# A change to a kernel

A Trainium2 kernel in raw Bass. Each change is traced through the code before it is run; then its result is given, and at the end why.

## The inputs

From the reference program:

~~~python
D_MODEL = 1024
BATCH = 1
SEQ = 256
DEPTH = 2
HEAD_DIM = 64
N_HEADS = D_MODEL // HEAD_DIM
SB_HEADS = N_HEADS // 2
NSA_HEADS = N_HEADS - SB_HEADS
NSA_KV_GROUPS = 2
FOX_HEADS = N_HEADS
CMP_LEN = 32
CMP_STRIDE = 16
SEL_LEN = 64
SEL_TOP = 16
WINDOW = 512
N_BRANCH = 3
Q_BLOCK = 128
ROPE_THETA = 500000.0
ROT_DIM = HEAD_DIM // 4
D_FF = 256 * ((8 * D_MODEL // 3 + 255) // 256)
CONV_WIDTH = 3
NORM_EPS = 1e-6
N_EVEN = (DEPTH + 1) // 2
N_ODD = DEPTH // 2
SB_W = SB_HEADS * HEAD_DIM
NSA_QW = NSA_HEADS * HEAD_DIM
NSA_KVW = NSA_KV_GROUPS * HEAD_DIM
EVEN_SPLITS = (SB_W, SB_W, SB_W, NSA_QW) + (NSA_KVW,) * 6 + (NSA_HEADS * N_BRANCH,)
EVEN_IN = sum(EVEN_SPLITS)
FOX_W = FOX_HEADS * HEAD_DIM
ODD_SPLITS = (FOX_W, FOX_W, FOX_W, FOX_HEADS)
ODD_IN = sum(ODD_SPLITS)
N_A_LAYERS = DEPTH // 2
N_B_LAYERS = DEPTH - N_A_LAYERS
D_FF_2 = 2816
A_HEADS = 8
A_KEY_DIM = 128
A_VAL_DIM = D_MODEL // A_HEADS
A_FORGET_DIM = A_HEADS * A_KEY_DIM
A_CHUNK = 64
B_GROUPS = 3
def setup_inputs(seed=0):
    out = dict(first_inputs(seed))
    for name, value in second_inputs(seed + 1).items():
        if name != "x":
            out[name + "_2"] = value
    return out
def setup_inputs(seed=0):
    import zlib
    import numpy as np
    out = dict(_drawn_inputs(seed))
    spreads = {}
    factors = {'ev_cmp_pos_k': 8.0, 'ffn_conv_b': 3.286, 'k_gain_2': 4.075, 'b_q_gain_2': 3.897}
    for name, (base, spread) in spreads.items():
        noise = np.random.default_rng([zlib.crc32(name.encode()), seed]).standard_normal(out[name].shape)
        drawn = base * np.exp(spread * noise) if base else spread * noise
        out[name] = jnp.asarray(drawn.astype(out[name].dtype))
    for name, factor in factors.items():
        out[name] = (out[name] * factor).astype(out[name].dtype)
    return out
~~~

## The kernel

This version passes the check below. Parts that the changes do not touch are left out, as marked.

~~~python
import math
from contextlib import ExitStack
import numpy as np
import concourse.bass as bass
from concourse import mybir
P = 128
T = 256
D = 1024
KT = D // P
DFF = 2816
CW = 256
NJ = DFF // CW
# ... lines 13 to 15 left out
DH = 64
N_CMP = 15
# ... lines 18 to 20 left out
U32 = mybir.dt.uint32
# ... lines 22 to 27 left out
GAIN_ROW = {"even": 0, "fox": 8, "conv0": 16, "conv1": 24, "final": 32, "kv": 40, "glu0": 48, "hgrn": 56,
            "glu1": 64, "glu2": 72, "dilated": 80, "glu3": 88}
ROW_OUT_GAIN, ROW_LB, ROW_KG, ROW_QG, VEC_ROWS = 96, 97, 113, 116, 119
CONV_ROWS = 4 * (DFF // P)
def constants():
    c = {}
    idx = np.arange(P)
# ... lines 35 to 52 left out
    c["causal"] = np.concatenate([np.zeros((P, P), np.float32), tri, tri], 1)
    st = (idx[:, None] < idx[None, :])
    one = np.ones((P, P), bool)
    keep = np.concatenate([st, one, st], 1)
    c["sb_negkeep"] = np.where(keep, -1.0, 0.0).astype(np.float32)
    c["sb_bias"] = np.where(keep, 0.0, NEG).astype(np.float32)
    c["suffix"] = (idx[:, None] >= idx[None, :]).astype(np.float32)
    tpos = (np.arange(2)[None, :, None] * P + idx[:, None, None])
# ... lines 61 to 71 stand in the diff
    sel[32 + np.arange(16), np.arange(16)] = -1.0
    c["selneg"] = sel
    c["dup16"] = (idx[None, :] == idx[:16, None] + 32 * (idx[None, :] >= 32)).astype(np.float32)
    u = np.arange(384)
    dist = 255 - u
    hot = np.zeros((32, 3, 384), np.float32)
    msk = np.zeros((16, 3, 384), np.float32)
# ... lines 79 to 101 left out
def build(nc, A, out, plan=PLAN):
    ctx = ExitStack()
    with ctx:
# ... lines 105 to 107 left out
        def sem(name):
            return ctx.enter_context(nc.semaphore(name))
# ... lines 110 to 113 left out
        xh = sb("xh", [P, KT, T], F32R)
        xl = sb("xl", [P, KT, T], F32R)
# ... lines 116 to 119 left out
        std_c, rs_c = sb("std_c", [P, 2]), sb("rs_c", [P, 2])
        vecs = sb("vecs", [P, VEC_ROWS])
        gain2 = sb("gain2", [P, KT])
        convv = sb("convv", [P, 2, CONV_ROWS])
        eps_c, one_c = sb("eps_c", [P, 1]), sb("one_c", [P, 1])
# ... lines 125 to 127 left out
        bank = [ctx.enter_context(nc.psum_tensor(f"bank{i}", [P, 512], F32)) for i in range(8)]
        arena_at = nc.sbuf_base
        arena = sb("arena", [P, ARENA])
        dk_r = nc.alloc_sbuf_tensor_at("dk_r", [P, 16, T], F32R, offset=arena_at)
        top = [0]
        def take(*shape, at=None):
            n = int(np.prod(shape))
            o = top[0] if at is None else at
            top[0] = o + n
            assert top[0] <= ARENA, top[0]
            v = arena[:, o:o + n]
            if len(shape) == 2:
                return v.rearrange("p (a b) -> p a b", a=shape[0])
            if len(shape) == 3:
                return v.rearrange("p (a b c) -> p a b c", a=shape[0], b=shape[1])
            return v
        layout = constants()[1]
        def block_consts(b):
            n = sum(w for _, w in layout[b].values())
            buf = take(n)
            return buf, {k: buf[:, o:o + w] for k, (o, w) in layout[b].items()}, sem(b + "_const_in")
        top[0] = 0
        DK, DV = take(24, T), take(2, 3 * D)
        F0 = top[0]
        vec_in = take(3, P)
        top[0] = ARENA - (8 + 6 + 1 + 1) * T
        sq, ssum, ssq, std_b = take(8, T), take(6, T), take(T), take(T)
        top[0] = F0
# ... lines 156 to 162 left out
        lo_ok = {"V": sem("lo_ok_v"), "P": sem("lo_ok_p")}
# ... lines 164 to 188 left out
        def cols(w, c0, n=CW):
            return ("cols", w, c0, n)
        W = {
            w: A[w] for w in ("ev_in", "ev_out", "od_in", "od_out", "hg_in", "hg_out", "kv", "dq", "do")
        }
        ffn_in, ffn_out = {}, {}
        for i, b in enumerate(("conv0", "conv1", "glu0", "glu1", "glu2", "glu3")):
            ffn_in[b], ffn_out[b] = A["ffn_in"][i], A["ffn_out"][i]
        streams = {
            "even": [cols("ev_in", CW * c) for c in (0, 2, 4, 8, 9, 10, 6, 7)] + [cols("ev_in", 2816, 24)]
            + [cols("ev_in", CW * c) for c in (1, 3, 5)]
# ... lines 200 to 206 stand in the diff
            + [cols("do", CW * c) for c in range(4)],
        }
        info = {}
        n_chunk = n_y = n_x = n_ff = n_st = n_xg = n_sq = 0
        def prep(block, y, after=None):
            nonlocal n_x, n_st, n_xg, n_sq
            r = {"y": y, "x0": n_x, "xg0": n_xg, "sq0": n_sq, "st": n_st, "kind": y if isinstance(y, str) else "add",
# ... lines 214 to 282 left out
        def hi_until(act, n):
            while done_hi[0] <= min(n, total_chunks - 1):
                split_hi(act, done_hi[0])
                done_hi[0] += 1
        def lo_until(dve, n):
            while done_lo[0] <= min(n, total_chunks - 1):
                if lo_by[done_lo[0]] == "V":
                    split_lo(dve, nc.vector, done_lo[0])
                done_lo[0] += 1
        def alpha(b):
            return 0.5 if b.startswith("glu") else 1.0
        before = {plan[i + 1] if i + 1 < len(plan) else "end": plan[i] for i in range(len(plan))}
# ... lines 295 to 302 left out
        class Soft:
            def __init__(self, units, ns, late, att, pt, nm, rr, copies, held=(), woven=False):
# ... lines 305 to 316 left out
                gates = sum(un.get("gate") is not None for un in units)
# ... lines 318 to 448 left out
                    rec_step(nc.vector.tensor_tensor(both[:, :, 2:4], both[:, :, 2:4], un["gate"], ALU.mult))
# ... lines 450 to 551 left out
        def pe_half(pe, n, B, mode, h, width=CW, first=None, tiles=None, acts=None, freed=False, ks=range(KT)):
# ... lines 553 to 574 left out
        def pe_chunk(pe, n, B, mode, width=CW, first=None, tiles=None, freed=False):
            for h in range(1 if mode == "fm" and width <= P else 2):
                pe_half(pe, n, B, mode, h, width, first, tiles, freed=freed)
        def pe_part_of(pe, n, B, h, ks, tiles, acts, order=tuple(range(KT))):
            if h == 0 and order[0] in ks:
                wait_split(pe, n)
                nc.tensor.matmul(B[:, :], zero16[:, :], zero16[:, :].unsqueeze(1).broadcast_to([1, 4, P]), start=True,
                                 stop=False, skip_group_check=True)
            wh, wl = slot(n, CW, hi), slot(n, CW, lo)
            e = slice(h * P, (h + 1) * P)
            for k in ks:
                tiles(k)
                last = product(B[:, h * T:(h + 1) * T], wh[:, k, e], wl[:, k, e], acts[0][:, k, :], acts[1][:, k, :],
                               False, k == order[-1], skip_group_check=True)
            if h == 1 and order[-1] in ks:
                last.then_inc(chunk_mul, 1)
        def pe_residual(pe, b, n0, tiles):
            for i in range(4):
                pe_chunk(pe, n0 + i, bank[4 + i], "fm", tiles=tiles if i == 0 else None, freed=i == 3)
        def first_xg(b):
            return info[b]["prep"]["xg0"]
        def ff_in(pe, j, par, n, F, first, it=None):
            if first is None:
                pe.wait_ge(ff_read, 2 * (F + j))
            for h in range(2):
                wait_split(pe, n + h, it)
                wh, wl = slot(n + h, of=hi), slot(n + h, of=lo)
                B = bank[2 * par + h]
# ... lines 603 to 645 left out
        def dve_ff_step(dve, b, j, par, F, first, conv, it=None):
# ... lines 647 to 698 left out
        def act_ff_step(act, b, j, par, F, first, conv, it=None):
# ... lines 700 to 709 left out
            else:
                layer, G = conv
                act.wait_ge(ff_conv, 3 * (G + j) + 3)
                for e in range(2):
                    last = nc.scalar.activation(ff_s[:, par, e, :], ff_c[:, par, e, :], ACT.Silu,
                                                bias=convv[:, layer, bass.ds(2 * j + (3 * (DFF // P) + e), 1)])
# ... lines 716 to 722 left out
        def ff_loop(eng, step, b, done, rescale=None):
# ... lines 724 to 741 left out
        def dve_prep(dve, b, scale):
# ... lines 743 to 750 left out
            for i in range(4):
                xs = x[:, 2 * i:2 * i + 2, :]
                if r["kind"] == "add":
                    kind, val = r["y"][i]
# ... lines 755 to 783 left out
            if b == FINAL:
# ... lines 785 to 787 left out
                nc.vector.tensor_tensor(fin_s[:, 4:6, :], fin_s[:, 0:2, :], fin_s[:, 2:4, :], ALU.add).then_inc(fin_dve, 1)
                dve.wait_ge(fin_dve, 2)
                nc.vector.tensor_tensor(fin_q, fin_s[:, 4, :], fin_s[:, 5, :], ALU.add).then_inc(fin_dve, 1)
            lo_until(dve, info[b]["c0"] + 3)
        def dve_rs(dve, b):
            st = info[b]["st"]
            dve.wait_ge(std_new, st)
            if b == FINAL:
                nc.vector.reciprocal(fin_rc, std_c[:, :])
                nc.vector.reciprocal(fin_rb, std_b[:, :]).then_inc(fin_dve, 1)
# ... lines 798 to 806 left out
                nc.vector.reciprocal(std_b[:, :], fin_vb).then_inc(fin_dve, 1)
                dve.wait_ge(fin_dve, 7)
                nc.vector.tensor_tensor(rs_c[:, :], std_c[:, :], fin_rc, ALU.mult)
                nc.vector.tensor_tensor(rs_b[:, :], std_b[:, :], fin_rb, ALU.mult).then_inc(rs_new, 1)
                dve.wait_ge(rs_new, st)
                return
            nc.vector.reciprocal(rs_c[:, :], std_c[:, :])
# ... lines 814 to 827 stand in the diff
            if r["kind"] == "regain" or outputs_in_xh(r):
                r["free0"] = n_free
                n_free += 3
        def act_prep(act, b):
            r = info[b]["prep"]
            if r["kind"] == "add" and r["y"][0][0] == "c":
                hi_until(act, r["y"][2][1] + 2 if b != "end" else total_chunks - 1)
# ... lines 835 to 838 left out
            by_tiles = r["kind"] == "regain" or outputs_in_xh(r)
            if info[b]["c0"] > 0 and not by_tiles:
                act.wait_ge(chunk_mul, info[b]["c0"] - 2)
            if b == plan[0]:
                hi_until(act, 0)
            for i in range(4):
                if r["kind"] != "regain":
                    act.wait_ge(x_new, r["x0"] + i + 1)
                if by_tiles:
                    act.wait_ge(*((xh_free, r["free0"] + i + 1) if i < 3 else (chunk_mul, info[b]["c0"])))
# ... lines 849 to 857 left out
            if b == FINAL:
                for t in range(KT):
                    nc.scalar.activation(fin_x2[:, t, :], x[:, t, :], ACT.Square,
                                         scale=vecs[:, GAIN_ROW["final"] + t:GAIN_ROW["final"] + t + 1]).then_inc(fin_act, 1)
# ... lines 862 to 869 left out
        def make_even():
            top[0] = 0
            top[0] = 16 * T
            out_h, out_l = dk_r[:, 0:8, :], dk_r[:, 8:16, :]
            SQ, SK, NQ = take(4, T), take(4, T), take(4, T)
# ... lines 875 to 877 left out
            KCV = take(2, T)
# ... lines 879 to 882 left out
            GT = take(2, 24)
# ... lines 884 to 902 left out
            consts, C, const_in = block_consts("even")
# ... lines 904 to 906 left out
            LK, AZ = take(4, 384), take(4, 384)
            pj_fm, pj_tm = sem("ev_fm"), sem("ev_tm")
# ... lines 909 to 923 left out
            gates = GT[:, :, :].rearrange("p t (e h b) -> p h e t b", e=2, b=3)
# ... lines 925 to 943 left out
            def sb_suffix(pe, grp):
                for i in range(4):
                    pe.wait_ge(lk_ok, 4 * grp + i + 1)
                    B, L = sb_bank(grp, i), LK[:, i, :]
# ... lines 948 to 1005 left out
            def halves(B):
                return B[:, :].rearrange("p (e t) -> p e t", e=2)
# ... lines 1008 to 1134 left out
            def out_part(pe, c, ks):
                for h in range(2):
                    if h == 0 and 0 in ks and c >= 2:
                        pe.wait_ge(*soft.at("o", c + 1))
                    pe_part_of(pe, n0 + 12 + c, bank[(3, 5, 6)[c]], h, ks, lambda k: pe.wait_ge(*of_tile(k)), (out_h, out_l),
                               tile_order)
# ... lines 1141 to 1332 left out
        def make_fox():
            top[0] = 0
            Q, KF, V = take(8, T), take(8, T), take(2, D)
# ... lines 1336 to 1378 left out
            def of_chunk(c):
                g, m = group_of(c)
                return (pj_tm, g + 1) if m == 2 else (pj_fm, 2 + 2 * g + m)
# ... lines 1382 to 1399 left out
            def out_part(c, h, ks):
                def run(pe):
                    if h == 0 and 0 in ks:
                        pe.wait_ge(*(of_chunk(12) if c == 0 else soft.at("masked", 16)))
                    pe_part_of(pe, n0 + 13 + c, bank[(3, 0, 1, 2)[c]], h, ks, lambda k: pe.wait_ge(*soft.at("o", k + 1)),
                               (out_h, out_l))
                return run
# ... lines 1407 to 1422 left out
            def pe_part(pe):
# ... lines 1424 to 1438 left out
            def dve_part(dve):
# ... lines 1440 to 1456 left out
                nc.vector.tensor_tensor(cum_r[32:48, :], bank[4][32:48, 0:T], cum_r[32:48, :].bitcast(F32),
                                        ALU.subtract).then_inc(cum_ok, 1)
                dve.wait_ge(const_in, 16)
                soft_dve(dve, soft)
            def act_part(act):
# ... lines 1462 to 1465 left out
                nc.scalar.activation(AB[0:16, :], AB[0:16, :], ACT.Exp, scale=-1.0).then_inc(f_abs, 1)
                act.wait_ge(f_abs, 2)
                nc.scalar.activation(AB[0:16, :], AB[0:16, :], ACT.Ln, bias=one_c[0:16, :]).then_inc(f_abs, 1)
                act.wait_ge(small_in, 16 * 3)
                nc.scalar.activation(sel_r[:, :], SEL_IN[:, :], ACT.Copy).then_inc(sel_ok, 1)
                act.wait_ge(rs_new, info["fox"]["st"])
# ... lines 1472 to 1474 left out
                nc.scalar.activation(cum_r[:, :], bank[4][:, 0:T], ACT.Copy).then_inc(cum_hi, 1)
                soft_act(act, soft)
            def act_ahead(act):
                act.dma_start(consts, A["consts_fox"]).then_inc(const_in, 16)
                act.dma_start(SEL_IN[:, :], A["selneg"]).then_inc(small_in, 16)
                act.dma_start(BF[0:16, :], A["b_f"]).then_inc(small_in, 16)
                act.dma_start(D16[0:16, :], A["dup16"]).then_inc(small_in, 16)
            assert top[0] <= F0
# ... lines 1483 to 1655 stand in the diff
                for c in range(4):
                    hi_until(act, n0 + c + 3)
                    act.wait_ge(pj_fm, c + 1)
# ... lines 1659 to 1716 stand in the diff
            s = {k: sem(f"{tag}_{k}") for k in ("lin", "sqr", "mean", "log", "rec", "done")}
            n0, st = info[tag]["c0"], info[tag]["st"]
            consts, C, const_in = block_c
            def mean(pe, c):
                if c == 0:
                    pe.wait_ge(const_in, 16)
                pe.wait_ge(s["sqr"], c + 1)
# ... lines 1724 to 1727 left out
            def pe_part(pe):
# ... lines 1729 to 1736 left out
            def dve_norm(dve, k):
                for k in (k, k + 1):
                    dve.wait_ge(s["rec"], k + 1)
                    d2 = dst[:, 2 * k:2 * k + 2, :]
                    nc.vector.scalar_tensor_tensor(d2, d2, gain(k // 4), tmp_r[k % 2], ALU.mult,
                                                   ALU.mult).then_inc(s["done"], 1)
            def dve_part(dve):
                rs2 = rs_b[:, :].unsqueeze(1).broadcast_to([P, 2, T])
                for c in range(12):
                    lo_until(dve, n0 + c + 2)
                    dve.wait_ge(chunk_mul, n0 + c + 1)
                    B = bank[c % 4][:, :].rearrange("p (e t) -> p e t", e=2)
# ... lines 1749 to 1764 left out
            def act_part(act):
# ... lines 1766 to 1777 left out
        def make_kv():
# ... lines 1779 to 1781 left out
            consts, C, const_in = block_consts("kv")
            n0 = info["kv"]["c0"]
            lin, sqr, mean_ok, log_ok, rec_ok, done = (sem("kv_" + k) for k in ("lin", "sqr", "mean", "log", "rec", "done"))
            small_in, rel_mm, rel_ok, v_ok = sem("kv_small_in"), sem("kv_rel_mm"), sem("kv_rel_ok"), sem("kv_v")
            def pe_part(pe):
# ... lines 1787 to 1821 left out
            def dve_part(dve):
                rs2 = rs_b[:, :].unsqueeze(1).broadcast_to([P, 2, T])
# ... lines 1824 to 1924 left out
            def take_out(dve, c, lows=True):
                if lows:
                    lo_until(dve, n0 + c + 2)
                dve.wait_ge(chunk_mul, n0 + c + 1)
                if c >= 6:
                    dve.wait_ge(*soft.at("qk", 3 * (2 * (c // 3) - 2)))
                d2, B, r2 = (turned_round(queries(c)),
                             *(v.rearrange("p e (a b) -> p e a b", a=2) for v in (
                                 bank_of(c)[:, :].rearrange("p (e t) -> p e t", e=2),
                                 rs_b[:, :].unsqueeze(1).broadcast_to([P, 2, T]))))
                nc.vector.tensor_tensor(d2, B, r2, ALU.mult).then_inc(lin, 1)
# ... lines 1936 to 1985 left out
            def out_part(c, h, ks):
                def run(pe):
                    if 0 < c and h == 0 and 0 in ks:
                        pe.wait_ge(*soft.at("masked", 48))
                    if c == 0 and h == 0 and 0 in ks:
                        pe.wait_ge(log_ok, 12)
                    pe_part_of(pe, n0 + 12 + c, bank[(3, 0, 1, 2)[c]], h, ks, lambda k: pe.wait_ge(*soft.at("o", k + 1)),
                               (out_h, out_l))
                return run
# ... lines 1995 to 2190 left out
ARENA = 25396
# ... lines 2192 to 2198 left out
    at = np.arange(2840)
# ... lines 2200 to 2204 left out
    whole = {"ev_in": ev_in, "ev_out": ev_out, "od_in": g["od_w_in"][0],
             "od_out": g["od_w_out"][0], "hg_in": g["a_w_in_2"][0], "hg_out": g["a_w_out_2"][0],
             "kv": g["w_kv_2"], "dq": g["b_w_q_2"][0], "do": g["b_w_o_2"][0]}
# ... lines 2208 to 2244 left out
~~~

## The check

Each version is built for the chip and then run in the instruction-level simulator with its race detector on. The run must end, and the outputs must be finite and agree with the reference within bounds. A version can fail by a data race, a semaphore race, a deadlock, NaN or inf, wrong values, a read of memory that it has not written, or a refusal by the build. The simulator fills memory that was never written with NaN and refuses most reads of bytes that still belong to an earlier tile. The race detector takes semaphore waits and drains, with what follows from them, as order. Queue order serves between TensorE's matmuls and transposes, except in the row-tile case below; on another engine it does not order a compute instruction's write after an earlier compute instruction's read, whatever the distance. It also counts as data races, when nothing orders them, two engines on one PSUM bank and 32-partition quadrant, reads included; two matmuls from different row tiles of one tiling mode into one bank and quadrant; and two Pool instructions in which different Q7 cores both read or both write the same 16 partitions, the cores being counted from each operand's start partition. A wait on an engine's compute instruction covers its earlier compute instructions. Most reads of SBUF or PSUM bytes last written under another tensor's name are refused, padding included.

## Change 1, to the kernel above

~~~diff
--- before.py
+++ after.py
@@ -61,11 +61,9 @@
     ok = (np.arange(N_CMP) * 16 + 31)[None, None, :] <= tpos
     c["cmp_bias"] = np.where(ok, 0.0, NEG).astype(np.float32).reshape(P, 2 * N_CMP)
     c["cmp_keep"] = ok.astype(np.float32).reshape(P, 2 * N_CMP)
-    lv = [np.eye(P, dtype=bool)]
-    for b in (64, 32, 16, 8, 4, 2, 1):
-        s, t = idx[:, None] // b, idx[None, :] // b
-        lv.append((s % 2 == 0) & (t == s + 1))
-    c["level"] = np.stack(lv, 1).astype(np.float32).reshape(P, 8 * P)
+    own, col = idx[:, None] % DH, np.arange(DH)[None, :]
+    lv = [own == col] + [(own // b % 2 == 0) & (col // b == own // b + 1) for b in (1, 2, 4, 8, 16, 32)]
+    c["level"] = np.stack(lv, 1).astype(np.float32).reshape(P, 7 * DH)
     c["block64"] = ((idx[:, None] // DH == idx[None, :] // DH) / np.float32(DH)).astype(np.float32)
     sel = np.zeros((P, 16), np.float32)
     sel[np.arange(16), np.arange(16)] = -1.0
@@ -200,7 +198,7 @@
             + [cols("ev_out", CW * c) for c in range(4)],
             "fox": [cols("od_in", 3072, 16)] + [cols("od_in", D * m + CW * g) for g in range(4) for m in range(3)]
             + [cols("od_out", CW * c) for c in range(4)],
-            "hgrn": [cols("hg_in", c0 + CW * c) for c0 in (D, 0, 3 * D, 2 * D) for c in range(4)]
+            "hgrn": [cols("hg_in", c0 + CW * c) for c0 in (D, 0, 2 * D, 3 * D) for c in range(4)]
             + [cols("hg_out", CW * c) for c in range(4)],
             "kv": [cols("kv", CW * (c // 2 + 12 * (c % 2))) for c in range(24)],
             "dilated": [cols("dq", CW * (4 * g + hg)) for hg in range(4) for g in range(3)]
@@ -814,14 +812,14 @@
             nc.vector.reciprocal(rs_b[:, :], std_b[:, :]).then_inc(rs_new, 1)
             dve.wait_ge(rs_new, st)
         def y_bank_of(b, i):
-            return bank[{"even": (3, 5, 6, 7), "fox": (3, 0, 1, 2),
+            return bank[{"even": (3, 5, 6, 7), "fox": (3, 0, 1, 2), "hgrn": (1, 0, 2, 4),
                          "dilated": (3, 0, 1, 2)}.get(info[b]["prep"]["after"], (4, 5, 6, 7))[i]]
         def dve_final(dve):
             for t in range(KT):
                 nc.vector.scalar_tensor_tensor(x[:, t, :], x[:, t, :], vecs[:, GAIN_ROW["final"] + t:GAIN_ROW["final"] + t + 1],
                                                fin_rb, ALU.mult, ALU.mult)
         def outputs_in_xh(r):
-            return r["kind"] == "add" and r["y"][0][0] == "c" and r["after"] not in ("even", "fox", "dilated")
+            return r["kind"] == "add" and r["y"][0][0] == "c" and r["after"] not in ("even", "fox", "hgrn", "dilated")
         n_free = 0
         for b in plan[1:]:
             r = info[b]["prep"]
@@ -1483,173 +1481,280 @@
             return {"pe": pe_part, "dve": dve_part, "act": act_part, "act_ahead": act_ahead}
         def make_hgrn():
             top[0] = 0
-            FP, SG, KK, Q, GG = (take(8, T) for _ in range(5))
-            LV = [take(8, T) for _ in range(2)]
-            V = take(2, D)
-            SA, SBt = take(8, T), take(8, P)
-            LB, OML = take(8), take(8)
-            OSQ, RN, OT = FP, LV[0], LV[1]
+            out_h, out_l = dk_r[:, 0:8, :], dk_r[:, 8:16, :]
+            FP, SG, KK = (take(8, T) for _ in range(3))
             consts, C, const_in = block_consts("hgrn")
             mean_e = take(P)
+            assert top[0] <= F0
+            Q, GG, QD = (take(8, T) for _ in range(3))
+            V = take(2, D)
+            W2, X2 = take(16, P), take(8, P)
+            FB = {1: SG}
+            for b in (2, 4, 8, 16, 32, 64):
+                FB[b] = take(8, T // b)
+            LB, OML = take(8), take(8)
+            assert top[0] <= ARENA - 16 * T
+            OSQ, RN, OT = take(4, T), take(4, T), take(4, T)
             mean_ok = sem("hg_mean_ok")
             pj_fm, pj_tm = sem("hg_fm"), sem("hg_tm")
             lb_d, lb_s, lb_o = sem("hg_lb_d"), sem("hg_lb_s"), sem("hg_lb_o")
-            sig, gate, lnf, silu, cum = sem("hg_sig"), sem("hg_gate"), sem("hg_ln"), sem("hg_silu"), sem("hg_cum")
-            d_k, d_q, l_e, l_k, l_q = sem("lv_dk"), sem("lv_dq"), sem("lv_exp"), sem("lv_k"), sem("lv_q")
-            l_mm, l_s = sem("lv_mm"), sem("lv_s")
+            sig, gate, silu = sem("hg_sig"), sem("hg_gate"), sem("hg_silu")
+            whole, qd, upd = sem("hg_whole"), sem("hg_qd"), sem("hg_upd")
+            l_mm, l_s, l_c = sem("lv_mm"), sem("lv_s"), sem("lv_c")
             o_h, o_l = sem("hg_o_h"), sem("hg_o_l")
             o_mm, o_sq, o_mean, o_rn, o_n, o_g = (sem("hg_o_mm"), sem("hg_o_sq"), sem("hg_o_mean"), sem("hg_o_rn"),
                                                   sem("hg_o_n"), sem("hg_o_g"))
             n0 = info["hgrn"]["c0"]
             st = info["hgrn"]["st"]
-            blocks = [128, 64, 32, 16, 8, 4, 2, 1]
-            groups = [("diag", 0, t, hh) for t in range(2) for hh in range(2)]
-            groups += [("cross", 0, 1, hh) for hh in range(2)]
-            groups += [("level", l, t, hh) for l in range(1, 8) for t in range(2) for hh in range(2)]
-            by_level = [groups[0:4], groups[4:6]] + [groups[6 + 4 * l:10 + 4 * l] for l in range(7)]
-            first_of = [0, 4] + [6 + 4 * l for l in range(7)]
-            def level_pe(pe, l):
-                if l == 0:
-                    pe.wait_ge(silu, 4)
-                    pe.wait_ge(gate, 16)
+            kinds = (0, 1, 2, 4, 8, 16, 32, 64, 128)
+            NS = len(kinds)
+            def chunk_bank(c):
+                return bank[c % 3]
+            def of_chunk(c):
+                return (pj_fm, c + 1) if c < 8 else (pj_tm, c - 7) if c < 12 else (pj_fm, c - 3)
+            def step_bank(g):
+                return bank[4 + g % 2]
+            def taken(g):
+                grp, k = divmod(g, NS)
+                return (l_s, 7 * grp + k + 1) if k < 7 else (l_c, 2 * grp + k - 6)
+            def pe_step(pe, g):
+                grp, k = divmod(g, NS)
+                b = kinds[k]
+                if g >= 2:
+                    pe.wait_ge(*taken(g - 2))
+                if k == 0:
+                    pe.wait_ge(silu, 2 * grp + 2)
+                    pe.wait_ge(gate, 8 * grp + 8)
+                elif k == 1:
+                    pe.wait_ge(qd, grp + 1)
                 else:
-                    pe.wait_ge(l_k, l)
-                    pe.wait_ge(l_q, l)
-                for i, (kind, lv, t, hh) in enumerate(by_level[l]):
-                    g = first_of[l] + i
-                    if g >= 3:
-                        pe.wait_ge(l_s, g - 2)
-                    B = bank[4 + g % 3]
-                    for k in range(4):
-                        hd = 4 * hh + k
-                        tt = slice(t * P, (t + 1) * P)
-                        if kind == "diag":
-                            lhs, rhs = KK[:, hd, tt], Q[:, hd, tt]
-                        elif kind == "cross":
-                            lhs, rhs = LV[0][:, hd, 0:P], LV[0][:, hd, P:T]
-                        else:
-                            lhs = rhs = LV[lv % 2][:, hd, tt]
-                        last = nc.tensor.matmul(B[:, k * P:(k + 1) * P], lhs, rhs, start=True, stop=True)
-                    last.then_inc(l_mm, 1)
+                    pe.wait_ge(upd, 7 * grp + k - 1)
+                B, q = step_bank(g), Q if k == 0 else QD
+                for i in range(4):
+                    hd = 4 * grp + i
+                    if b == 128:
+                        last = nc.tensor.matmul(B[:, i * P:(i + 1) * P], KK[:, hd, 0:P], q[:, hd, P:T], start=True, stop=True)
+                        continue
+                    for t in range(2):
+                        o = slice((2 * i + t) * DH, (2 * i + t + 1) * DH)
+                        if b == 64:
+                            last = nc.tensor.matmul(B[0:DH, o], KK[:, hd, t * P:t * P + DH], q[:, hd, t * P + DH:(t + 1) * P],
+                                                    start=True, stop=True)
+                            continue
+                        for j in range(2):
+                            at = slice(t * P + j * DH, t * P + (j + 1) * DH)
+                            last = nc.tensor.matmul(B[j * DH:(j + 1) * DH, o], KK[:, hd, at], q[:, hd, at], start=True,
+                                                    stop=True)
+                last.then_inc(l_mm, 1)
+            def dve_step(dve, g):
+                grp, k = divmod(g, NS)
+                b = kinds[k]
+                if k < 8:
+                    dve.wait_ge(l_mm, g + 1)
+                if k < 7:
+                    B = step_bank(g)[:, :].rearrange("p (s t) -> p s t", t=DH)
+                    dst = W2[:, 8 * grp:8 * grp + 8, 0:DH]
+                    m = C["level"][:, k * DH:(k + 1) * DH]
+                    if k == 0:
+                        ins = nc.vector.tensor_tensor(dst, B, m.unsqueeze(1).broadcast_to([P, 8, DH]), ALU.mult)
+                    else:
+                        dve.wait_ge(l_s, 7 * grp + k)
+                        ins = nc.vector.copy_predicated(dst, m.bitcast(U32).unsqueeze(1).broadcast_to([P, 8, DH]), B)
+                    ins.then_inc(l_s, 1)
+                hs = slice(4 * grp, 4 * grp + 4)
+                if 1 <= k < 7:
+                    n = 4 * T // (2 * b)
+                    kv, qv = [v[:, hs, :].rearrange("p h (n two b) -> p (h n) two b", two=2, b=b) for v in (KK, QD)]
+                    f = FB[b][:, hs, :].rearrange("p h (n two) -> p (h n) two", two=2)
+                    nc.vector.tensor_tensor(kv[:, :, 0, :], kv[:, :, 0, :], f[:, :, 1:2].broadcast_to([P, n, b]), ALU.mult)
+                    nc.vector.tensor_tensor(qv[:, :, 1, :], qv[:, :, 1, :], f[:, :, 0:1].broadcast_to([P, n, b]),
+                                            ALU.mult).then_inc(upd, 1)
+                elif k == 7:
+                    kv, qv = KK[:, hs, 0:DH], QD[:, hs, P + DH:T]
+                    nc.vector.tensor_tensor(kv, kv, FB[64][:, hs, 1:2].broadcast_to([P, 4, DH]), ALU.mult)
+                    nc.vector.tensor_tensor(qv, qv, FB[64][:, hs, 2:3].broadcast_to([P, 4, DH]), ALU.mult).then_inc(upd, 1)
+            def act_step(act, g):
+                grp, k = divmod(g, NS)
+                if k < 7:
+                    return
+                act.wait_ge(l_mm, g + 1)
+                if k == 7:
+                    nc.scalar.activation(W2[0:DH, 8 * grp:8 * grp + 8, DH:P], step_bank(g)[0:DH, :].rearrange(
+                        "p (s t) -> p s t", t=DH), ACT.Copy).then_inc(l_c, 1)
+                else:
+                    nc.scalar.activation(X2[:, 4 * grp:4 * grp + 4, :], step_bank(g)[:, :].rearrange(
+                        "p (h t) -> p h t", t=P), ACT.Copy).then_inc(l_c, 1)
+            def out_bank(p):
+                return bank[6 + p % 2]
+            def pe_values(pe, grp):
+                pe.wait_ge(pj_tm, 2 * grp + 2)
+                pe.wait_ge(l_c, 2 * grp + 2)
+                if grp:
+                    pe.wait_ge(o_n, 2)
+                def rows(p, r, start):
+                    for e in range(2):
+                        hd = 2 * p + e
+                        for t in range(2):
+                            o = out_bank(p)[:, e * T + t * P + r:e * T + (t + 1) * P]
+                            last = nc.tensor.matmul(o, V[r:r + DH, t, hd * P:(hd + 1) * P],
+                                                    W2[r:r + DH, 2 * hd + t, 0:P - r], start=start and e == 0 and t == 0,
+                                                    stop=not start and e == 1, skip_group_check=True)
+                    if not start:
+                        last.then_inc(o_mm, 1)
+                def across(p):
+                    for e in range(2):
+                        hd = 2 * p + e
+                        nc.tensor.matmul(out_bank(p)[:, e * T + P:(e + 1) * T], V[:, 0, hd * P:(hd + 1) * P],
+                                         X2[:, hd, :], start=False, stop=False, skip_group_check=True)
+                p = 2 * grp
+                rows(p, 0, True)
+                rows(p + 1, DH, True)
+                across(p)
+                across(p + 1)
+                rows(p, DH, False)
+                rows(p + 1, 0, False)
+            mean_bank = (3, 3, 3, 5)
+            def pe_mean(pe, p):
+                pe.wait_ge(o_sq, p + 1)
+                pe.wait_ge(mean_ok, 1)
+                if p in (1, 2):
+                    pe.wait_ge(o_rn, p)
+                nc.tensor.matmul(bank[mean_bank[p]][:, :], mean_e[:, :], OSQ[:, 2 * (p % 2):2 * (p % 2) + 2, :], start=True,
+                                 stop=True).then_inc(o_mean, 1)
+            def act_square(act, p):
+                act.wait_ge(o_mm, p + 1)
+                nc.scalar.activation(OSQ[:, 2 * (p % 2):2 * (p % 2) + 2, :], halves(out_bank(p)), ACT.Square).then_inc(o_sq, 1)
+            def act_root(act, p):
+                act.wait_ge(o_mean, p + 1)
+                nc.scalar.activation(RN[:, 2 * (p % 2):2 * (p % 2) + 2, :], halves(bank[mean_bank[p]]), ACT.Sqrt,
+                                     bias=eps_c[:, :]).then_inc(o_rn, 1)
+            def dve_norm(dve, p):
+                two = slice(2 * (p % 2), 2 * (p % 2) + 2)
+                dve.wait_ge(o_rn, p + 1)
+                nc.vector.reciprocal(RN[:, two, :], RN[:, two, :]).then_inc(o_n, 1)
+                dve.wait_ge(o_n, 2 * p + 1)
+                nc.vector.scalar_tensor_tensor(OT[:, two, :], halves(out_bank(p)), vecs[:, ROW_OUT_GAIN:ROW_OUT_GAIN + 1],
+                                               RN[:, two, :], ALU.mult, ALU.mult).then_inc(o_n, 1)
+            def dve_gate(dve, p):
+                two = slice(2 * (p % 2), 2 * (p % 2) + 2)
+                dve.wait_ge(silu, 5 + p)
+                dve.wait_ge(o_n, 2 * p + 2)
+                nc.vector.tensor_tensor(OT[:, two, :], OT[:, two, :], GG[:, 2 * p:2 * p + 2, :], ALU.mult).then_inc(o_g, 1)
+            def act_high(act, p):
+                act.wait_ge(o_g, p + 1)
+                nc.scalar.activation(out_h[:, 2 * p:2 * p + 2, :], OT[:, 2 * (p % 2):2 * (p % 2) + 2, :],
+                                     ACT.Copy).then_inc(o_h, 1)
+            def dve_low(dve, p):
+                dve.wait_ge(o_h, p + 1)
+                two = slice(2 * p, 2 * p + 2)
+                nc.vector.tensor_tensor(out_l[:, two, :], OT[:, 2 * (p % 2):2 * (p % 2) + 2, :], out_h[:, two, :].bitcast(F32),
+                                        ALU.subtract).then_inc(o_l, 1)
+            def halves(B):
+                return B[:, :].rearrange("p (e t) -> p e t", e=2)
+            def out_part(pe, c, ks):
+                for h in range(2):
+                    if h == 0 and 0 in ks:
+                        pe.wait_ge(*of_chunk((13, 15, 14)[c]))
+                    pe_part_of(pe, n0 + 16 + c, bank[(1, 0, 2)[c]], h, ks, lambda k: pe.wait_ge(o_l, k // 2 + 1),
+                               (out_h, out_l))
             def pe_part(pe):
-                done = 0
-                for c in range(16):
+                for c in range(6):
                     if c == 2:
                         pe_stats(pe, "hgrn")
-                    if c >= 4:
-                        pe.wait_ge(pj_fm, min(c - 3, 12))
-                    pe_chunk(pe, n0 + c, bank[c % 4], "tm" if c >= 12 else "fm",
-                             first=first_xg("hgrn") if c == 0 else None)
-                    if c >= 9 and done < 9:
-                        level_pe(pe, done)
-                        done += 1
-                for l in range(done, 9):
-                    level_pe(pe, l)
-                pe.wait_ge(pj_tm, 4)
-                pe.wait_ge(l_s, len(groups))
-                pe.wait_ge(mean_ok, 1)
-                for p in range(4):
-                    for e in range(2):
-                        hd = 2 * p + e
-                        o = bank[p][:, e * T:(e + 1) * T]
-                        nc.tensor.matmul(o, V[:, 0, hd * P:(hd + 1) * P], SA[:, hd, :], start=True, stop=False)
-                        last = nc.tensor.matmul(o[:, P:T], V[:, 1, hd * P:(hd + 1) * P], SBt[:, hd, :], start=False,
-                                                stop=True)
-                    last.then_inc(o_mm, 1)
-                for p in range(4):
-                    pe.wait_ge(o_sq, p + 1)
-                    nc.tensor.matmul(bank[4 + p][:, :], mean_e[:, :], OSQ[:, 2 * p:2 * p + 2, :], start=True,
-                                     stop=True).then_inc(o_mean, 1)
-                pe_residual(pe, "hgrn", n0 + 16, lambda k: pe.wait_ge(o_l, k // 2 + 1))
+                    if c >= 3:
+                        pe.wait_ge(*of_chunk(c - 3))
+                    pe_chunk(pe, n0 + c, chunk_bank(c), "fm", first=first_xg("hgrn") if c == 0 else None)
+                for i in range(20):
+                    c, h = 6 + i // 2, i % 2
+                    if h == 0:
+                        pe.wait_ge(*of_chunk(c - 3))
+                    pe_half(pe, n0 + c, chunk_bank(c), "tm" if 8 <= c < 12 else "fm", h)
+                    if i == 9:
+                        pe_values(pe, 0)
+                    if i < 2 * NS:
+                        pe_step(pe, i)
+                    if i in (11, 12):
+                        pe_mean(pe, i - 11)
+                    if i == 18:
+                        pe_values(pe, 1)
+                for p in (2, 3):
+                    pe_mean(pe, p)
+                for c in range(3):
+                    out_part(pe, c, range(4))
+                for k in (4, 6):
+                    for c in range(3):
+                        out_part(pe, c, (k, k + 1))
+                for h in range(2):
+                    pe_half(pe, n0 + 19, bank[4], "fm", h, acts=(out_h, out_l))
             def dve_part(dve):
                 rs2 = rs_b[:, :].unsqueeze(1).broadcast_to([P, 2, T])
                 nc.vector.memset(mean_e[:, :], 1.0 / P).then_inc(mean_ok, 1)
                 def evac(c):
-                    lo_until(dve, n0 + c + 2)
                     dve.wait_ge(chunk_mul, n0 + c + 1)
-                    B = bank[c % 4][:, :].rearrange("p (e t) -> p e t", e=2)
-                    dst = (FP, Q, GG)[c // 4][:, 2 * (c % 4):2 * (c % 4) + 2, :]
-                    nc.vector.tensor_tensor(dst, B, rs2, ALU.mult).then_inc(pj_fm, 1)
+                    dst = {0: FP, 1: Q, 3: GG}[c // 4][:, 2 * (c % 4):2 * (c % 4) + 2, :]
+                    nc.vector.tensor_tensor(dst, halves(chunk_bank(c)), rs2, ALU.mult).then_inc(pj_fm, 1)
+                def gates(c):
+                    for hd in (2 * c, 2 * c + 1):
+                        dve.wait_ge(sig, 2 * c + 2)
+                        nc.vector.tensor_scalar(SG[:, hd, :], SG[:, hd, :], OML[:, hd:hd + 1], LB[:, hd:hd + 1], ALU.mult,
+                                                ALU.add).then_inc(gate, 1)
+                        nc.vector.tensor_scalar(KK[:, hd, :], KK[:, hd, :], OML[:, hd:hd + 1], None,
+                                                ALU.mult).then_inc(gate, 1)
+                def decayed(grp):
+                    dve.wait_ge(silu, 2 * grp + 2)
+                    hs = slice(4 * grp, 4 * grp + 4)
+                    nc.vector.tensor_tensor(QD[:, hs, :], Q[:, hs, :], SG[:, hs, :], ALU.mult).then_inc(qd, 1)
                 nc.vector.tensor_tensor(LB[:, :], vecs[:, ROW_LB:ROW_LB + 8], vecs[:, ROW_LB + 8:ROW_LB + 16],
                                         ALU.subtract).then_inc(lb_d, 1)
                 dve.wait_ge(lb_s, 1)
                 nc.vector.tensor_scalar(OML[:, :], LB[:, :], -1.0, 1.0, ALU.mult, ALU.add).then_inc(lb_o, 1)
                 dve.wait_ge(lb_o, 1)
+                lo_until(dve, n0 + 2)
                 for c in range(4):
                     evac(c)
-                for hd in range(8):
-                    dve.wait_ge(sig, 2 * (hd // 2) + 2)
-                    nc.vector.tensor_scalar(SG[:, hd, :], SG[:, hd, :], OML[:, hd:hd + 1], LB[:, hd:hd + 1], ALU.mult,
-                                            ALU.add).then_inc(gate, 1)
-                    nc.vector.tensor_scalar(KK[:, hd, :], KK[:, hd, :], OML[:, hd:hd + 1], None,
-                                            ALU.mult).then_inc(gate, 1)
-                for c in range(4, 8):
-                    evac(c)
-                dve.wait_ge(lnf, 1)
-                for hd in range(8):
-                    nc.vector.tensor_tensor_scan(FP[:, hd, :], one_c[:, :].broadcast_to([P, T]), SG[:, hd, :], 0.0, ALU.mult,
-                                                 ALU.add).then_inc(cum, 1)
-                dve.wait_ge(cum, 8)
-                evac(8)
-                def diff(l):
-                    b, buf = blocks[l], LV[l % 2]
-                    if l >= 2:
-                        dve.wait_ge(l_mm, first_of[l])
-                    cv = FP[:, :, :].rearrange("p h (n two b) -> p (h n) two b", two=2, b=b)
-                    lv = buf[:, :, :].rearrange("p h (n two b) -> p (h n) two b", two=2, b=b)
-                    ref = cv[:, :, 1, 0:1].broadcast_to([P, 8 * T // (2 * b), b])
-                    nc.vector.tensor_tensor(lv[:, :, 0, :], ref, cv[:, :, 0, :], ALU.subtract).then_inc(d_k, 1)
-                def keys(l):
-                    b, buf = blocks[l], LV[l % 2]
-                    dve.wait_ge(l_e, l + 1)
-                    kv = KK[:, :, :].rearrange("p h (n two b) -> p (h n) two b", two=2, b=b)
-                    lv = buf[:, :, :].rearrange("p h (n two b) -> p (h n) two b", two=2, b=b)
-                    nc.vector.tensor_tensor(lv[:, :, 0, :], lv[:, :, 0, :], kv[:, :, 0, :], ALU.mult).then_inc(l_k, 1)
-                def take_out(l):
-                    for i, (kind, lv, t, hh) in enumerate(by_level[l]):
-                        g = first_of[l] + i
-                        dve.wait_ge(l_mm, g + 1)
-                        B = bank[4 + g % 3][:, :].rearrange("p (h t) -> p h t", h=4)
-                        hs = slice(4 * hh, 4 * hh + 4)
-                        dst = SBt[:, hs, :] if t and kind != "cross" else SA[:, hs, 0:P]
-                        m = C["level"][:, lv * P:(lv + 1) * P]
-                        if kind == "diag":
-                            ins = nc.vector.tensor_tensor(dst, B, m.unsqueeze(1).broadcast_to([P, 4, P]), ALU.mult)
-                        elif kind == "cross":
-                            ins = nc.vector.tensor_copy(SA[:, hs, P:T], B)
-                        else:
-                            ins = nc.vector.copy_predicated(dst, m.bitcast(U32).unsqueeze(1).broadcast_to([P, 4, P]), B)
-                        ins.then_inc(l_s, 1)
-                more = [9, 10, 11]
+                    lo_until(dve, n0 + c + 3)
+                    if c >= 1:
+                        gates(c - 1)
+                evac(4)
+                gates(3)
+                lo_until(dve, n0 + 7)
+                dve.wait_ge(gate, 16)
+                for m, b in enumerate((2, 4, 8, 16, 32, 64)):
+                    f = FB[b // 2][:, :, :].rearrange("p h (n two) -> p (h n) two", two=2)
+                    if m >= 1:
+                        dve.wait_ge(whole, m)
+                    nc.vector.tensor_tensor(FB[b][:, :, :].rearrange("p h n -> p (h n)"), f[:, :, 0], f[:, :, 1],
+                                            ALU.mult).then_inc(whole, 1)
+                evac(5)
+                decayed(0)
+                dve.wait_ge(whole, 6)
                 dve.wait_ge(const_in, 16)
-                diff(0)
-                for l in range(8):
-                    keys(l)
-                    if more:
-                        evac(more.pop(0))
-                    lo_until(dve, n0 + l + 11)
-                    take_out(l)
-                    if l + 1 < 8:
-                        diff(l + 1)
-                take_out(8)
-                def outputs_low(p):
-                    dve.wait_ge(o_h, p + 1)
-                    two = slice(2 * p, 2 * p + 2)
-                    nc.vector.tensor_tensor(xl[:, two, :], OT[:, two, :], xh[:, two, :].bitcast(F32),
-                                            ALU.subtract).then_inc(o_l, 1)
-                for p in range(4):
-                    dve.wait_ge(o_rn, 5 + p)
-                    dst = OT[:, 2 * p:2 * p + 2, :]
-                    nc.vector.scalar_tensor_tensor(dst, bank[p][:, :].rearrange("p (e t) -> p e t", e=2),
-                                                   vecs[:, ROW_OUT_GAIN:ROW_OUT_GAIN + 1], RN[:, 2 * p:2 * p + 2, :],
-                                                   ALU.mult, ALU.mult).then_inc(o_n, 1)
-                    dve.wait_ge(o_n, p + 1)
-                    nc.vector.tensor_tensor(dst, dst, GG[:, 2 * p:2 * p + 2, :], ALU.mult).then_inc(o_g, 1)
-                    if p >= 1:
-                        outputs_low(p - 1)
-                outputs_low(3)
+                for i in range(20):
+                    c, h = 6 + i // 2, i % 2
+                    if i < 2 * NS:
+                        dve_step(dve, i)
+                    if i == 4:
+                        decayed(1)
+                    if h == 0:
+                        lo_until(dve, n0 + c + 2)
+                    elif c < 8 or c >= 12:
+                        evac(c)
+                    if i in (13, 14):
+                        dve_norm(dve, i - 13)
+                    if i in (15, 17):
+                        dve_gate(dve, (i - 15) // 2)
+                    if i in (16, 18):
+                        dve_low(dve, (i - 16) // 2)
+                lo_until(dve, n0 + 18)
+                dve_norm(dve, 2)
+                dve_gate(dve, 2)
+                dve_norm(dve, 3)
+                dve_low(dve, 2)
+                dve_gate(dve, 3)
+                dve_low(dve, 3)
+            def act_ahead(act):
+                act.dma_start(consts, A["consts_hgrn"]).then_inc(const_in, 16)
             def act_part(act):
-                act.dma_start(consts, A["consts_hgrn"]).then_inc(const_in, 16)
                 hi_until(act, n0 + 2)
                 act.wait_ge(lb_d, 1)
                 nc.scalar.activation(LB[:, :], LB[:, :], ACT.Sigmoid).then_inc(lb_s, 1)
@@ -1659,58 +1764,47 @@
                     two = slice(2 * c, 2 * c + 2)
                     nc.scalar.activation(SG[:, two, :], FP[:, two, :], ACT.Sigmoid).then_inc(sig, 1)
                     nc.scalar.activation(KK[:, two, :], FP[:, two, :], ACT.Sigmoid, scale=-1.0).then_inc(sig, 1)
-                act.wait_ge(gate, 15)
-                nc.scalar.activation(SG[:, :, :], SG[:, :, :], ACT.Ln).then_inc(lnf, 1)
-                for c in range(4):
-                    hi_until(act, n0 + c + 7)
-                    act.wait_ge(pj_fm, 5 + c)
-                    nc.scalar.activation(Q[:, 2 * c:2 * c + 2, :], Q[:, 2 * c:2 * c + 2, :], ACT.Silu).then_inc(silu, 1)
+                def silu_of(c):
+                    dst, n = (Q, c + 1) if c < 8 else (GG, c - 3)
+                    act.wait_ge(pj_fm, n)
+                    two = slice(2 * (c % 4), 2 * (c % 4) + 2)
+                    nc.scalar.activation(dst[:, two, :], dst[:, two, :], ACT.Silu).then_inc(silu, 1)
                 act.wait_ge(rs_new, st)
+                hi_until(act, n0 + 7)
+                silu_of(4)
+                silu_of(5)
                 def v_out(c):
                     act.wait_ge(chunk_mul, n0 + c + 1)
                     for t in range(2):
-                        last = nc.scalar.activation(V[:, t, (c - 12) * CW:(c - 11) * CW],
-                                                    bank[c % 4][:, t * CW:(t + 1) * CW], ACT.Copy, scale=rs_c[:, t:t + 1])
+                        last = nc.scalar.activation(V[:, t, (c - 8) * CW:(c - 7) * CW],
+                                                    chunk_bank(c)[:, t * CW:(t + 1) * CW], ACT.Copy, scale=rs_c[:, t:t + 1])
                     last.then_inc(pj_tm, 1)
-                for l in range(8):
-                    hi_until(act, n0 + l + 11)
-                    act.wait_ge(d_k, l + 1)
-                    act.wait_ge(d_q, l + 1)
-                    nc.scalar.activation(LV[l % 2][:, :, :], LV[l % 2][:, :, :], ACT.Exp).then_inc(l_e, 1)
-                    if 4 <= l:
-                        v_out(12 + l - 4)
-                act.wait_ge(pj_fm, 12)
-                nc.scalar.activation(GG[:, :, :], GG[:, :, :], ACT.Silu).then_inc(silu, 1)
-                for p in range(4):
-                    act.wait_ge(o_mm, p + 1)
-                    nc.scalar.activation(OSQ[:, 2 * p:2 * p + 2, :], bank[p][:, :].rearrange("p (e t) -> p e t", e=2),
-                                         ACT.Square).then_inc(o_sq, 1)
-                for p in range(4):
-                    act.wait_ge(o_mean, p + 1)
-                    nc.scalar.activation(RN[:, 2 * p:2 * p + 2, :], bank[4 + p][:, :].rearrange("p (e t) -> p e t", e=2),
-                                         ACT.Ln, bias=eps_c[:, :]).then_inc(o_rn, 1)
-                for p in range(4):
-                    act.wait_ge(o_rn, p + 1)
-                    nc.scalar.activation(RN[:, 2 * p:2 * p + 2, :], RN[:, 2 * p:2 * p + 2, :], ACT.Exp,
-                                         scale=-0.5).then_inc(o_rn, 1)
-                for p in range(4):
-                    act.wait_ge(o_g, p + 1)
-                    nc.scalar.activation(xh[:, 2 * p:2 * p + 2, :], OT[:, 2 * p:2 * p + 2, :], ACT.Copy).then_inc(o_h, 1)
-            def pool_part(pool):
-                for l in range(8):
-                    b, buf = blocks[l], LV[l % 2]
-                    cv = FP[:, :, :].rearrange("p h (n two b) -> p (h n) two b", two=2, b=b)
-                    lv = buf[:, :, :].rearrange("p h (n two b) -> p (h n) two b", two=2, b=b)
-                    qv = Q[:, :, :].rearrange("p h (n two b) -> p (h n) two b", two=2, b=b)
-                    ref = cv[:, :, 1, 0:1].broadcast_to([P, 8 * T // (2 * b), b])
-                    pool.wait_ge(cum, 8)
-                    if l >= 2:
-                        pool.wait_ge(l_mm, first_of[l])
-                    nc.gpsimd.tensor_tensor(lv[:, :, 1, :], cv[:, :, 1, :], ref, ALU.subtract).then_inc(d_q, 1)
-                    pool.wait_ge(silu, 4)
-                    pool.wait_ge(l_e, l + 1)
-                    nc.gpsimd.tensor_tensor(lv[:, :, 1, :], lv[:, :, 1, :], qv[:, :, 1, :], ALU.mult).then_inc(l_q, 1)
-            return {"pe": pe_part, "dve": dve_part, "act": act_part, "pool": pool_part}
+                for i in range(20):
+                    c, h = 6 + i // 2, i % 2
+                    if h == 0:
+                        hi_until(act, n0 + c + 2)
+                    elif 8 <= c < 12:
+                        v_out(c)
+                    else:
+                        silu_of(c)
+                    if i < 2 * NS:
+                        act_step(act, i)
+                    if i == 10:
+                        act_square(act, 0)
+                        act_square(act, 1)
+                    if i in (11, 12):
+                        act_root(act, i - 11)
+                    if i in (15, 17):
+                        act_high(act, (i - 15) // 2)
+                    if i == 18:
+                        act_square(act, 2)
+                        act_square(act, 3)
+                act_root(act, 2)
+                act_root(act, 3)
+                hi_until(act, n0 + 18)
+                act_high(act, 2)
+                act_high(act, 3)
+            return {"pe": pe_part, "dve": dve_part, "act": act_part, "act_ahead": act_ahead}
         def turned_round(v):
             return v.rearrange("p e (a b) -> p e a b", a=2)[:, :, :, ::-1]
         def make_head_norm(tag, dst, gain, tmp_sq, tmp_r, block_c, reverse=False):
~~~

### Trace

1. The hunks in order.
- `c["level"]`: 7 masks of width `DH`, shape [128, 448].
- `streams["hgrn"]`: chunks 8-11 become columns `2 * D` (V), chunks 12-15 columns `3 * D` (GG).
- `y_bank_of`: hgrn's outputs sit in banks (1, 0, 2, 4).
- `outputs_in_xh`: hgrn leaves the set; `n_free` shrinks.
- `make_hgrn`: new arena layout (`out_h`, `out_l` under `dk_r`; `QD`, `W2`, `X2`, `FB`); chunks in banks 0-2, steps in 4-5, outputs in 6-7, means in (3, 3, 3, 5); semaphores `whole`, `qd`, `upd`, `l_c`; constants load moves to `act_ahead`.
- `act_part`: `silu_of`, Sqrt in place of Ln and Exp; `pool_part` removed with its waits on `cum`, `l_mm`, `silu`, `l_e`.

2. Space, in fp32 elements. FP, SG, KK end at 6144; the constants and `mean_e` follow. `F0` = 6144 + 6144 = 12288, met unless the constants exceed about 6000. Q, GG, QD 6144, V 2048, W2 2048, X2 1024, FB 8·(128+64+32+16+8+4) = 2016, LB and OML 16: 13296. With 448 for the masks and 128 for `mean_e` the top is 20016 against `ARENA - 16 * T` = 21300. OSQ, RN, OT add 3072, giving 23088 of 25396. The full constant layout is left out; up to 1284 further columns would fit. OSQ spans about 20016-21040, RN and OT reach into `sq`, short of `ssq` at 24884. The statistics precede `rs_new`, which DVE and ScalarE await early.

3. Semaphore counts. `silu` counts chunks 4, 5, then 6, 7 (i = 1, 3), then 12-15 (i = 13, 15, 17, 19) as 5-8. `dve_gate` waits `5 + p`: GG chunk 12+p. `of_chunk(12)` = (`pj_fm`, 9), the ninth evac. `taken(7)` = (`l_c`, 1), `taken(9)` = (`l_s`, 8), `taken(17)` = (`l_c`, 4). `upd` rises at k = 1..7, seven per group; step k waits `7 * grp + k - 1`, the update made after step k-1. All agree.

4. Does anything wait in a cycle? PE i = 9 `pe_values(0)` needs `pj_tm` 2 (ScalarE i = 7) and `l_c` 2 (i = 8). Step 9 needs `silu` 4; step 10 needs `qd` 2 (DVE i = 4). DVE i = 13 `dve_norm(0)` needs `o_rn` 1 from ScalarE i = 11, behind PE `pe_mean(0)` at i = 11, behind `o_sq` at ScalarE i = 10. ScalarE i = 15 runs `silu_of(13)` (evac at DVE i = 15, after PE i = 15), then `act_high(0)`, met by `dve_gate(0)` in that DVE trip. PE i = 18 needs `l_c` 4 (ScalarE i = 17). No cycle among these; `split_hi` and `split_lo` are left out.

5. Are KK and QD overwritten while TensorE reads them? For k < 8 `dve.wait_ge(l_mm, g + 1)` precedes the update. Successive updates on DVE: DVE waits `l_mm` of step g, and PE waited `upd` of step g-1, whose increment also covers the earlier `kv` write. `FB` reads follow `dve.wait_ge(whole, 6)`; `decayed(1)` reads SG after `gate` 16 and Q after `silu` 4. Ordered.

6. Step banks 4 and 5. Step g waits `taken(g - 2)`, the reader of the same bank; each step has one reader, DVE for k < 7, ScalarE for 7 and 8. The `j` matmuls write different quadrants from one row tile with `start=True`, and nothing accumulates. `pe_mean(3)` into bank 5 follows `l_c` 4 (step 17, bank 5), waited in `pe_values(1)`. Chunk 19 into bank 4 follows step 16's copy, `l_c` 3. Bank 3: `pe_mean(1)` and `(2)` wait `o_rn` p.

7. Output banks, group 0: p = 0 in bank 6, p = 1 in bank 7. `rows(0, 0, True)` clears bank 6's bits once and overwrites all four 128-column blocks; `across` and `rows(0, 64, False)` add. `rows(1, 64, True)` writes columns 64-127 of each block; `across(1)` adds on the upper half of the t = 1 blocks and overwrites the lower half; `rows(1, 0, False)` overwrites the t = 0 lower halves and adds elsewhere. Sums are right. W2 is read at [0:64, 0:128] and [64:128, 0:64], both written. Writes of the two row tiles into one bank have full-row `across` matmuls between them; the Trainium skill, "TensorE: Matmul & The Clock Gate", states that matmuls start and end in program order, but whether the check takes that matmul as order across row tiles is not stated. Open, possible.

8. Output banks, group 1. `pe_values(1)` writes bank 6 (p = 2) and bank 7 (p = 3). Who read them last? `dve_norm(p)` increments `o_n` twice: reciprocal gives `2 * p + 1`, the `scalar_tensor_tensor` reading `halves(out_bank(p))` gives `2 * p + 2`. Bank 6 is released at 2, bank 7 at 4. The wait is `pe.wait_ge(o_n, 2)`, which covers bank 6 alone. Bank 7 is read by `dve_norm(1)` at DVE i = 14, after `dve_step(14)`. Does another PE wait reach past it? At PE i = 16, step 16 (grp 1, k = 7) waits `upd` ≥ 7 + 6 = 13, raised by `dve_step(15)` (k = 6, the sixth update of group 1), which DVE issues after `dve_norm(1)`. A wait on that instruction covers DVE's earlier ones, so the read of bank 7 is closed before i = 18. ScalarE's `act_square(1)` is covered by `o_sq` 2 at `pe_mean(1)`.

9. Two readers of one bank? DVE reads bank 6 after `o_rn` p+1, which follows ScalarE's square through `o_sq` and `o_mean`. Sequential.

10. Reuse of OSQ, RN, OT. `act_square(2)` overwrites what `pe_mean(0)` read; `o_mm` 3 covers that matmul. `act_root(2)` overwrites RN[0:2], read by `dve_norm(0)`: PE's wait on `o_n` 2 carries through `o_mean` 3; RN[2:4] through `upd` 13 and `o_mean` 4. `dve_norm(2)` writes OT[0:2], read on DVE by `dve_low(0)` at i = 16, after `dve_step(16)`. Is `o_l` 1 or a later DVE increment awaited? DVE i = 17 runs `evac(14)`, then `dve_gate(1)` (`o_g` 2); ScalarE `act_high(1)` waits `o_g` 2, then later raises `o_rn` 3, which `dve_norm(2)` awaits. Closed.

11. OT[2:4]: `dve_low(1)` reads it at DVE i = 18; `dve_norm(3)` rewrites it. Later DVE increments: `evac(15)` at i = 19 raises `pj_fm` 12. ScalarE i = 19 `silu_of(15)` waits `pj_fm` 12, then `act_root(3)` raises `o_rn` 4, awaited by `dve_norm(3)`. That orders the write after the read.

12. `out_h` aliases FP and `out_l` aliases SG. `act_high(0)` writes FP's bytes, read by ScalarE's sigmoids; `sig` 8 went to DVE and returns through `o_g` 1. `dve_low(0)` writes SG[0:2], read by `dve_step(1)`, long covered via `upd` and `l_mm`. `dve_low(2)` writes SG[4:6], read at step 10, covered alike. Reads under `dk_r` follow `o_l` k//2+1, so each tile is written under that name first.

13. Values. SG = f, KK = 1-f, QD = Q·f. At level b the score pairs key s with query t in the next block: KK carries the f product after s within its block, QD the product up to t. The update multiplies even-block keys by the odd block's product and odd-block queries by the even block's. After b = 32, level 64 is right; k = 7 scales KK[0:64] by `FB[64][1]` and QD[192:256] by `FB[64][2]`, right for level 128. Reciprocal of Sqrt equals the old exp(-0.5·ln). `out_part` banks (1, 0, 2) wait chunks 13, 15, 14, whose banks are 1, 0, 2, matching `y_bank_of`.

14. Weighing. The weak-looking `o_n` ≥ 2 is the riskiest new access: the write of bank 7 in `pe_values(1)`, closed by `pe.wait_ge(upd, 7 * grp + k - 1)` at step 16. No certain fault was found. Remaining is the row-tile question of step 7, which would appear as a data race. The forecast is a pass.

Verdict before the run: it passes the check (chance of passing: 66 in 100).

### Result

The version failed with a data race.

~~~text
PsumBankConflict: PSUM bank conflict (core 0): PE WRITE(bank6) and the earlier PE WRITE(bank6) both use PSUM bank 6, partitions 0-31, and nothing orders them: the earlier instruction is PE instruction #7398 and engine PE is only synchronized with PE instructions through #7370. PSUM collision: two Tensor Engine matmuls from different row tiles (stationary operands at SBUF partitions 0 and 64, tiling mode 64x128) write the same PSUM bank quadrant (partitions 0-127 and 0-127) without ordering. The PE array runs different row tiles of one tiling mode concurrently; on trn2 this is NRT error 1004 (PSUM_COLLISION) at 4 or more fp32 columns per matmul and silently wrong sums at 1-2 columns.
Prior Instruction I-8525 :  PE Matmult out=[dt.float32@bank6_set+384:[[512, 128], [1, 128]]] in=[dt.float32@arena_set+15296:[[25396, 64], [1, 128]], dt.float32@arena_set+14016:[[25396, 64], [1, 128]]] start_tensor_calc=False stop_tensor_calc=False tile_size=(64, 128) tile_position=(0, 0) 
Current Instruction I-8534 :  PE Matmult out=[dt.float32@bank6_set+64:[[512, 128], [1, 64]]] in=[dt.float32@arena_set+1640256:[[25396, 64], [1, 64]], dt.float32@arena_set+1638208:[[25396, 64], [1, 128]]] start_tensor_calc=False stop_tensor_calc=False tile_size=(64, 128) tile_position=(64, 0) 
~~~

## Trying a fix

Step 7 left this fault open. I-8525, tile position (0, 0), is the last matmul of `rows(0, 0, True)`: bank 6, column 384. I-8534, tile position (64, 0), is the first of `rows(0, DH, False)`. The full-row `across` matmuls between them give no order. Bank 7 and group 1 share the fault; one wait per group must split both.

~~~diff
--- before.py
+++ after.py
@@ -1502,4 +1502,5 @@
             whole, qd, upd = sem("hg_whole"), sem("hg_qd"), sem("hg_upd")
             l_mm, l_s, l_c = sem("lv_mm"), sem("lv_s"), sem("lv_c")
+            rows_in = sem("hg_rows_in")
             o_h, o_l = sem("hg_o_h"), sem("hg_o_l")
             o_mm, o_sq, o_mean, o_rn, o_n, o_g = (sem("hg_o_mm"), sem("hg_o_sq"), sem("hg_o_mean"), sem("hg_o_rn"),
@@ -1605,11 +1606,13 @@
                     for e in range(2):
                         hd = 2 * p + e
-                        nc.tensor.matmul(out_bank(p)[:, e * T + P:(e + 1) * T], V[:, 0, hd * P:(hd + 1) * P],
-                                         X2[:, hd, :], start=False, stop=False, skip_group_check=True)
+                        last = nc.tensor.matmul(out_bank(p)[:, e * T + P:(e + 1) * T], V[:, 0, hd * P:(hd + 1) * P],
+                                                X2[:, hd, :], start=False, stop=False, skip_group_check=True)
+                    return last
                 p = 2 * grp
                 rows(p, 0, True)
                 rows(p + 1, DH, True)
                 across(p)
-                across(p + 1)
+                across(p + 1).then_inc(rows_in, 1)
+                pe.wait_ge(rows_in, grp + 1)
                 rows(p, DH, False)
                 rows(p + 1, 0, False)
~~~

The last `across` matmul completes after both first `rows` calls, so the wait covers them before the other row tile starts in bank 6 or 7. `rows_in` rises once per group, and the waits are for 1 and 2, so no cycle arises. One semaphore is added where the change dropped several. Sums stay as they were. The main risk is a second fault in the output half, which the first run never reached; a pass is likelier than not. Chance of passing: 82 in 100.

The patched version passed the check.

The run confirms that one wait per group orders both banks; the patched version was not run on a chip. It cures the fault and keeps every row slice. It asks slightly more than the rule does: the closing `rows` calls also wait for the `across` matmuls, where only the opening `rows` calls need to be complete, so any overlap there is given up. The printed lines of the change show no other such place.

## Why change 1 failed

The check's rule decides: queue order serves between TensorE's matmuls and transposes, except between matmuls from different row tiles of one tiling mode that write one PSUM bank and quadrant. The Trainium skill, "PSUM — Partial Sum Buffer", agrees that software must synchronise different row tiles on one bank. Before the change, the output matmuls took `V[:, 0, ...]` and `V[:, 1, ...]` with all 128 rows, one row tile. On a chip an overlap would raise the error that the message names; whether the intervening matmuls prevent it was not run.

The trace in hindsight. Step 7 left the pair "Open, possible", holding that "whether the check takes that matmul as order across row tiles is not stated". The check does state it, in its exception to queue order. Starting and ending in program order also does not mean that one matmul ends before another starts.

`pe_values` as changed has all its waits above `rows(p, 0, True)` and none between that call and `rows(p, DH, False)`, which makes the fault certain. Step 14 then wrote "No certain fault was found" and ranked `o_n` ≥ 2 as riskiest; the patched version keeps that wait and passes. The counts of steps 2, 3 and 8 hold on recount.

To carry over. When a change splits a matmul's contraction into slices that lie in different row tiles of one tiling mode and write one PSUM bank and quadrant, look for a semaphore wait or a drain that covers the first row tile's last matmul before the second row tile's first. Other matmuls issued in between do not count as that order.
